# A change to a kernel

A Trainium2 kernel in Tile. Each change is traced through the code before it is run; then its result is given, and at the end why.

## The inputs

From the reference program:

~~~python
D_MODEL = 1024
BATCH = 1
SEQ = 256
DEPTH = 2
N_EVEN = (DEPTH + 1) // 2
N_ODD = DEPTH // 2
N_SUB = 3
D_FF = 2816
EPS = 1e-6
POOL_WINDOWS = (2, 4, 8, 16)
POOL_GROUPS = len(POOL_WINDOWS)
POOL_WIDTH = D_MODEL // 2
POOL_GROUP_DIM = POOL_WIDTH // POOL_GROUPS
DIFF_HEADS = 4
DIFF_HEAD_DIM = 64
DIFF_V_DIM = 2 * DIFF_HEAD_DIM
DIFF_QK_WIDTH = DIFF_HEADS * 2 * DIFF_HEAD_DIM
DIFF_WIDTH = DIFF_HEADS * DIFF_V_DIM
Q_BLOCK = 128
EVEN_IN = POOL_WIDTH + 2 * DIFF_QK_WIDTH + DIFF_WIDTH
EVEN_MIX = POOL_WIDTH + DIFF_WIDTH
MLSTM_HEADS = 4
MLSTM_QK_DIM = 128
MLSTM_V_DIM = 256
MLSTM_CHUNK = 128
MLSTM_QK_WIDTH = MLSTM_HEADS * MLSTM_QK_DIM
MLSTM_V_WIDTH = MLSTM_HEADS * MLSTM_V_DIM
ODD_IN = 2 * MLSTM_QK_WIDTH + 2 * MLSTM_V_WIDTH + 2 * MLSTM_HEADS
ODD_MIX = MLSTM_V_WIDTH
kernel_name = "hybrid_pool_diffattn_mlstm_macaron_adaln"
~~~

The reference program's inputs, by name, type and shape:

~~~text
x: float32 [1, 256, 1024]
c: float32 [1, 1024]
w_mod: float32 [2, 1024, 9216]
b_mod: float32 [2, 9216]
norm_g: float32 [2, 3, 1024]
w_ffn_gate: float32 [2, 2, 1024, 2816]
w_ffn_up: float32 [2, 2, 1024, 2816]
w_ffn_down: float32 [2, 2, 2816, 1024]
w_in_even: float32 [1, 1024, 2048]
w_pool: float32 [1, 4, 128, 128]
pool_scale: float32 [1, 512]
diff_lambda: float32 [1, 4, 64]
diff_subln_g: float32 [1, 128]
w_out_even: float32 [1, 1024, 1024]
w_in_odd: float32 [1, 1024, 3080]
b_gates_odd: float32 [1, 2, 4]
mlstm_norm_g: float32 [1, 1024]
w_out_odd: float32 [1, 1024, 1024]
final_g: float32 [1024]
~~~

## The kernel

This version passes the check below.

~~~python
from contextlib import ExitStack
import concourse.bass as bass
import concourse.tile as tile
from concourse import mybir
from concourse.masks import make_identity
from concourse._compat import with_exitstack
F32 = mybir.dt.float32
F32R = mybir.dt.float32r
AF = mybir.ActivationFunctionType
ALU = mybir.AluOpType
AX = mybir.AxisListType
P = 128
D = 1024
T = 256
KT = D // P
FF = 2816
NF = FF // P
DEPTH = 2
NSUB = 3
EPS = 1e-6
NEG = -1.0e30
CHUNK_UNITS = 16
HALF_UNITS = 8
WINDOWS = (2, 4, 8, 16)
LAMBDA_INIT = 0.2
NH = 4
XC = T + 2
def _blocks(text):
    return [(v[0], int(v[1])) for v in text.split()]
EVEN_IN_ORDER = _blocks("q0 k0 v0 q1 k1 v1 q2 k2 v2 q3 k3 v3 u3 u2 u1 u0")
EVEN_OFF = {"u": 0, "q": 4, "k": 8, "v": 12}
EVEN_OUT_K = (4, 5, 6, 3, 2, 7, 1, 0)
ODD_IN_ORDER = _blocks("k0 q0 v0 v1 k1 q1 v2 v3 k2 q2 v4 v5 k3 q3 v6 v7 o0 o1 o2 o3 o4 o5 o6 o7")
ODD_OFF = {"q": 0, "k": 4, "v": 8, "o": 16}
NSTART = 8
NEARLY = 5
CONST_BASE = 16512
RAW_PHASE, HIGH_PHASE, LOW_PHASE = 128, 448, 192
SKIP = 192
START_BLOCKS = [(f, i) for f in range(NSTART) for i in range(2)]
PACK, PACK2 = {}, {}
def _lay(d, items):
    o = 0
    for n, w in items:
        d[n] = (o, o + w)
        o += w
    return o
NPACK = _lay(PACK, (("norm_g", 48), ("final_g", 8), ("b_mod", 144), ("pool_scale", 4), ("subln_g", 1),
                    ("mlstm_g", 8), ("b_gates", 1)))
NPACK2 = _lay(PACK2, (("w_gates", 64), ("w_pool", 512), ("lam", 256)))
def sweep(blocks, ks, group=2, late=1):
    blocks, ks = list(blocks), list(ks)
    for b in blocks[:group]:
        for k in ks[:-late]:
            yield b, k
    for k in ks[-late:]:
        for b in blocks[:group]:
            yield b, k
    for b in blocks[group:]:
        for k in ks:
            yield b, k
def ffn_blocks():
    return [(f, i) for f in range(NF) for i in range(2)]
def ffn_sweep(first):
    if not first:
        yield from sweep(ffn_blocks(), range(KT))
        return
    for k in range(KT):
        for b in START_BLOCKS:
            yield b, k
    for b in ffn_blocks()[len(START_BLOCKS):]:
        for k in range(KT):
            yield b, k
def weight_units():
    units = []
    for l in range(DEPTH):
        for s in range(2):
            units += [((("gate", "up")[i], l, s), k, f) for (f, i), k in ffn_sweep(l == 0 and s == 0)]
            units += [(("down", l, s), f, n) for n, f in sweep(range(KT), range(NF))]
            if s == 1:
                continue
            if l % 2 == 0:
                units += [(("in_even", l // 2), k, EVEN_OFF[a] + i) for (a, i), k in sweep(EVEN_IN_ORDER, range(KT))]
                units += [(("out_even", l // 2), k, n) for n, k in sweep(range(KT), EVEN_OUT_K, 3, 2)]
            else:
                units += [(("in_odd", l // 2), k, ODD_OFF[a] + i) for (a, i), k in sweep(ODD_IN_ORDER, range(KT))]
                units += [(("out_odd", l // 2), k, n) for n, k in sweep(range(KT), range(KT), 4, 2)]
    return units
def mod_order():
    out = []
    for g in range(0, DEPTH * NSUB * 3, 3):
        norm = [(g + w) * KT + k for k in range(KT) for w in range(2)]
        out += norm
        if g:
            out[-2 * KT:-2 * KT] = [(g - 1) * KT + k for k in range(KT)]
    return out + [(DEPTH * NSUB * 3 - 1) * KT + k for k in range(KT)]
MOD_POINTS = ((8, 8), (41, 32), (72, 44), (104, 56), (124, 68), (145, 72))
def mod_schedule(nchunks):
    out = []
    for j in range(nchunks):
        v = 8.0 if j <= MOD_POINTS[0][0] else 72.0
        for (a, va), (b, vb) in zip(MOD_POINTS, MOD_POINTS[1:]):
            if a < j <= b:
                v = va + (vb - va) * (j - a) / (b - a)
        out.append(int(v + 1e-9))
    return out
@with_exitstack
def trunk_kernel(ctx: ExitStack, tc: tile.TileContext, xT, crow, pack, pack2, wst, mst, outT):
    nc = tc.nc
    nchunks = wst.shape[0]
    const = ctx.enter_context(tc.tile_pool(name="const", bufs=1))
    raw_pool = ctx.enter_context(tc.tile_pool(name="raw", bufs=5))
    wh_pool = ctx.enter_context(tc.tile_pool(name="wh", bufs=4))
    wl_pool = ctx.enter_context(tc.tile_pool(name="wl", bufs=4))
    tmp = ctx.enter_context(tc.tile_pool(name="tmp", bufs=2))
    small = ctx.enter_context(tc.tile_pool(name="small", bufs=2))
    skip = ctx.enter_context(tc.tile_pool(name="skip", bufs=1))
    hids = [ctx.enter_context(tc.tile_pool(name="hid0", bufs=23))]
    skip2 = ctx.enter_context(tc.tile_pool(name="skip2", bufs=1))
    hids.append(ctx.enter_context(tc.tile_pool(name="hid1", bufs=23)))
    ps_one = ctx.enter_context(tc.tile_pool(name="ps_one", bufs=8, space=bass.MemoryType.PSUM))
    uid = [0]
    def nm(s):
        uid[0] += 1
        return f"{s}_{uid[0]}"
    def one():
        return ps_one.tile([P, 512], F32, tag="one", name=nm("one"))
    turn = [0]
    def slot(dt=F32, i=None):
        if i is None:
            i = turn[0] = 1 - turn[0]
        return hids[i].tile([P, T], dt, tag="hid", name=nm("hid"))
    def slots():
        return slot(F32R, 0), slot(F32R, 1)
    def scol(n, w=1, bufs=None):
        kw = {} if bufs is None else {"bufs": bufs}
        return small.tile([P, w], F32, tag=n, name=nm(n), **kw)
    at = [CONST_BASE]
    def fixed(name, w, dt=F32, shape=None):
        at[0] += -(-w * 4 // 32) * 32
        return const.tile(shape or [P, w], dt, name=name)
    def fill(pool, w, name):
        if w:
            pool.tile([P, w // 4], F32, name=name)
    def up_to(phase, mod):
        w = (phase - at[0]) % mod
        at[0] += w
        fill(const, w, nm("fill"))
    modc, xh, xl = [], [], []
    for i in range(2 * KT):
        if i % 2 == 0:
            up_to(RAW_PHASE, 256)
        if i == KT:
            up_to(RAW_PHASE + 256, 512)
        (xh if i < KT else xl).append(fixed(f"x{i}", XC, F32R))
        if i % 2 == 1 and len(modc) < DEPTH * NSUB * 3:
            modc += [fixed(f"mod{len(modc) + j}", KT) for j in range(6)]
    mhalf = fixed("mhalf", 2)
    wgh = fixed("wgh", 64, F32R)
    up_to(HIGH_PHASE, 512)
    xs = [[fixed(f"xs{k}", T, F32R)] for k in range(KT)]
    wgl = fixed("wgl", 64, F32R)
    up_to(LOW_PHASE, 512)
    for k in range(KT):
        xs[k].append(fixed(f"xs{k}l", T, F32R))
    pk = fixed("pk", NPACK)
    pk2 = fixed("pk2", NPACK2)
    cact = fixed("cact", D)
    xa = fixed("xa", KT * T, shape=[P, KT, T])
    x = [xa[:, k, :] for k in range(KT)]
    rext = fixed("rext", XC)
    ident = fixed("ident", P)
    ones = fixed("ones", P)
    gc, hg = fixed("gc", 1), fixed("hg", KT)
    ghalf = fixed("ghalf", DEPTH * NSUB * 3 * KT)
    mask2 = fixed("mask2", P, F32R)
    identr = fixed("identr", P, F32R)
    maskT = fixed("maskT", P)
    tri = fixed("tri", P)
    band = fixed("band", len(WINDOWS) * 3 * P, shape=[P, len(WINDOWS), 3 * P])
    up_to(0, 512)
    fill(skip, SKIP, "skip")
    fill(skip2, (LOW_PHASE - HIGH_PHASE) % 512, "skip2")
    def pcol(n, i=0, w=1):
        if n in PACK:
            return pk[:, PACK[n][0] + i:PACK[n][0] + i + w]
        return pk2[:, PACK2[n][0] + i:PACK2[n][0] + i + w]
    cr = raw_pool.tile([P, 2048], F32, tag="raw", name="cr")[0:1, 0:D]
    nc.scalar.dma_start(cr, crow)
    nc.scalar.dma_start(pk, pack)
    for k in range(0, KT, 4):
        nc.sync.dma_start(xa[:, k:k + 4, :], xT[:, k:k + 4, :])
    nc.vector.memset(ones, 1.0)
    onesr = xs[KT - 1][1]
    nc.vector.tensor_copy(onesr, ones[:, 0:1].broadcast_to([P, T]))
    junk = scol("junk", 1)
    nc.scalar.activation(junk, ones[:, 0:1], AF.Silu)
    warm = one()
    def warm_up(n):
        for _ in range(n):
            tc.keep_in_program_order(nc.tensor.matmul(warm[:, 0:T], lhsT=onesr[:, 0:P], rhs=onesr, start=True,
                                                         stop=True))
    for i in range(2):
        ps = one()
        nc.tensor.matmul(ps, lhsT=ones[0:1, :], rhs=cr[:, i * 512:(i + 1) * 512], start=True, stop=True)
        nc.scalar.activation(cact[:, i * 512:(i + 1) * 512], ps, AF.Silu)
    nc.vector.memset(mhalf, -0.5)
    nc.vector.memset(rext[:, T:XC], 1.0)
    make_identity(nc, ident)
    def constants():
        m3 = tmp.tile([P, 2, 3 * P], F32, tag="sc", name="m3")[:, 0, 0:P]
        g = nc.gpsimd
        def band_mask(w, lo, n, b):
            m = band[:, b, lo:lo + n]
            yield lambda: g.affine_select(out=m, in_=m, pattern=[[1, n]], compare_op=ALU.is_ge, fill=0.0,
                                          base=0, channel_multiplier=-1)
            yield lambda: g.affine_select(out=m, in_=m, pattern=[[-1, n]], compare_op=ALU.is_ge, fill=0.0,
                                          base=w - 1, channel_multiplier=1)
            yield lambda: g.tensor_tensor(out=m[:, 0:P], in0=m[:, 0:P], in1=ident, op=ALU.subtract)
        yield lambda: g.memset(m3, 0.0)
        yield lambda: g.affine_select(out=m3, in_=m3, pattern=[[-1, P]], compare_op=ALU.is_ge, fill=NEG, base=0,
                                      channel_multiplier=1)
        yield lambda: g.tensor_copy(mask2, m3)
        yield lambda: g.tensor_copy(identr, ident)
        yield lambda: g.memset(maskT, 0.0)
        yield lambda: g.affine_select(out=maskT, in_=maskT, pattern=[[1, P]], compare_op=ALU.is_ge,
                                      fill=NEG, base=0, channel_multiplier=-1)
        yield lambda: g.memset(tri, 1.0)
        yield lambda: g.affine_select(out=tri, in_=tri, pattern=[[1, P]], compare_op=ALU.is_ge,
                                      fill=0.0, base=0, channel_multiplier=-1)
        for b, w in enumerate(WINDOWS):
            yield lambda: g.memset(band[:, b, :], 1.0 / w)
            for t in range(w - 1):
                yield lambda: g.memset(band[:, b, t:t + 1], 1.0 / (t + 1))
            for lo, n in ((0, T), (T, P)):
                yield from band_mask(w, lo, n, b)
    def constants_lane(behind):
        for i, piece in enumerate(constants()):
            with tc.issue_after(behind):
                piece()
            if i % 2:
                yield 4
        nc.sync.dma_start(pk2, pack2)
        yield 64
        nc.gpsimd.tensor_copy(wgh, pcol("w_gates", 0, 64))
        nc.gpsimd.tensor_tensor(out=wgl, in0=pcol("w_gates", 0, 64), in1=wgh.bitcast(F32), op=ALU.subtract)
    mod_sched = mod_schedule(nchunks)
    mods = mod_order()
    mod_done = [0]
    mod_wait = []
    def mod_chunk(parts=1):
        m = mod_done[0]
        mod_done[0] += 1
        r = raw_pool.tile([P, 2048], F32, tag="raw", name=nm("rawm"))
        w = 2048 // parts
        for i in range(parts):
            nc.sync.dma_start(r[:, i * w:(i + 1) * w], mst[m][:, i * w:(i + 1) * w])
        mod_wait.append((m, r))
    def mod_column(n):
        g = n // KT
        if g % 3 == 2 and (g // 3) % NSUB != 1:
            return 0.5, ghalf[:, n:n + 1]
        return 1.0, pcol("b_mod", n)
    def mod_sums(keep, sums=None):
        while len(mod_wait) > keep:
            m, r = mod_wait[0]
            if sums is None:
                mod_wait.pop(0)
            for i in range(2) if sums is None else range(sums):
                n = mods[2 * m + i]
                if n in mod_ready:
                    continue
                ri = r[:, i * D:(i + 1) * D]
                factor, first = mod_column(n)
                nc.vector.tensor_tensor_reduce(
                    out=ri, in0=ri, in1=cact, scale=factor, scalar=first,
                    op0=ALU.mult, op1=ALU.add, accum_out=modc[n // KT][:, n % KT:n % KT + 1])
                mod_ready[n] = True
            if sums is not None:
                return
    mod_ready = {}
    def mod_step(fresh):
        if mod_wait and mods[2 * mod_wait[0][0]] in mod_ready:
            mod_sums(len(mod_wait) - 1)
        elif mod_wait and fresh:
            mod_sums(0, 1)
    whs, wls, raws = {}, {}, {}
    loaded, split_done, unit_next = [0], [0], [0]
    look = [2]
    def load_half(i):
        c, sl = i // 2, slice((i % 2) * 1024, (i % 2 + 1) * 1024)
        if i % 2 == 0:
            raws[c] = raw_pool.tile([P, 2048], F32, tag="raw", name=nm("raww"))
            loaded[0] = c + 1
        nc.sync.dma_start(raws[c][:, sl], wst[c][:, sl])
    def high(i):
        whs[i] = wh_pool.tile([P, 1024], F32R, tag="wh", name=nm("wh"))
        nc.scalar.activation(whs[i], raws[i // 2][:, (i % 2) * 1024:(i % 2 + 1) * 1024], AF.Copy)
    def split_to(h):
        while split_done[0] <= min(h, 2 * nchunks - 1):
            i = split_done[0]
            split_done[0] += 1
            c = i // 2
            if loaded[0] <= c:
                while mod_done[0] < mod_sched[c]:
                    mod_chunk()
                raws[c] = raw_pool.tile([P, 2048], F32, tag="raw", name=nm("raww"))
                nc.sync.dma_start(raws[c], wst[c])
                loaded[0] = c + 1
            src = raws[c][:, (i % 2) * 1024:(i % 2 + 1) * 1024]
            if i not in whs:
                high(i)
            wls[i] = wl_pool.tile([P, 1024], F32R, tag="wl", name=nm("wl"))
            ins = nc.vector.tensor_tensor(out=wls[i], in0=src, in1=whs[i].bitcast(F32), op=ALU.subtract)
            with tc.issue_after(ins.ins):
                mod_step(i % 2 == 1)
    lanes = []
    def step(lane):
        try:
            lane[1] = unit_next[0] + next(lane[0])
        except StopIteration:
            lanes.remove(lane)
    def spawn(gen):
        lanes.append([gen, unit_next[0]])
        step(lanes[-1])
    def tick():
        for lane in list(lanes):
            if lane in lanes and lane[1] <= unit_next[0]:
                step(lane)
    def run_until(cond):
        while not cond():
            assert lanes
            for lane in list(lanes):
                if lane in lanes:
                    step(lane)
    def unit():
        u = unit_next[0]
        h = u // HALF_UNITS
        split_to(h + look[0])
        tick()
        unit_next[0] += 1
        sl = slice((u % HALF_UNITS) * P, (u % HALF_UNITS + 1) * P)
        return whs[h][:, sl], wls[h][:, sl]
    def mm3(out, r, start, stop, skip=False):
        wh, wl = unit()
        rh, rl = r
        nc.tensor.matmul(out, lhsT=wh, rhs=rh, start=start, stop=False, skip_group_check=skip)
        nc.tensor.matmul(out, lhsT=wl, rhs=rh, start=False, stop=False, skip_group_check=skip)
        nc.tensor.matmul(out, lhsT=wh, rhs=rl, start=False, stop=stop, skip_group_check=skip)
    def gemm(order, ks, rhs, out, done, early=()):
        ks = list(ks)
        for b, k in order:
            r = (xh[k], xl[k]) if b in early else rhs(k)
            mm3(out(b), r, k == ks[0], k == ks[-1])
            if k == ks[-1]:
                done(b)
    def need_mod(g, k0=0, k1=KT):
        while not all(g * KT + k in mod_ready for k in range(k0, k1)):
            mod_sums(len(mod_wait) - 1)
    A_cols = {}
    def mod_cols(l, s, k):
        if (l, s) not in A_cols:
            A_cols[(l, s)] = scol("acol", KT)
        g = (l * NSUB + s) * 3
        for w in range(2):
            need_mod(g + w, k, k + 1)
        a = A_cols[(l, s)][:, k:k + 1]
        nc.vector.scalar_tensor_tensor(out=a, in0=modc[g + 1][:, k:k + 1], scalar=1.0,
                                       in1=pcol("norm_g", (l * NSUB + s) * KT + k), op0=ALU.add, op1=ALU.mult)
        return a, modc[g][:, k:k + 1]
    stat = {}
    def square(k, eng, alone=False):
        if k == 0:
            stat["acc"], stat["sq"] = tmp.tile([P, XC], F32, tag="acc", name=nm("acc"))[:, 0:T], None
            nc.scalar.activation(stat["acc"], x[k], AF.Square)
            return
        sq = tmp.tile([P, T], F32, tag="sq", name=nm("sq"))
        nc.scalar.activation(sq, x[k], AF.Square)
        if alone:
            stat["sq"] = sq
        else:
            eng.tensor_tensor(out=stat["acc"], in0=stat["acc"], in1=sq, op=ALU.add)
    def prep_x(k, key):
        ak, bk = mod_cols(*key, k)
        bk = bk.broadcast_to([P, 2])
        nc.scalar.activation(xh[k][:, 0:T], x[k], AF.Copy, scale=ak)
        nc.vector.scalar_tensor_tensor(out=xl[k][:, 0:T], in0=x[k], scalar=ak, in1=xh[k][:, 0:T].bitcast(F32),
                                       op0=ALU.mult, op1=ALU.subtract)
        nc.vector.tensor_copy(xh[k][:, T:XC], bk)
        nc.vector.tensor_tensor(out=xl[k][:, T:XC], in0=bk, in1=xh[k][:, T:XC].bitcast(F32), op=ALU.subtract)
    def rstd_cols(ss, n, width, tag):
        v = scol(tag + "v", width)
        nc.vector.tensor_scalar(out=v, in0=ss, scalar1=1.0 / n, scalar2=EPS, op0=ALU.mult, op1=ALU.add)
        r = scol(tag + "r", width)
        nc.gpsimd.tensor_tensor(out=r, in0=v, in1=mhalf[:, 0:width], op=ALU.pow)
        return r
    def stats_sum():
        ps = one()
        for i in range(2):
            sl = slice(i * P, (i + 1) * P)
            parts = [v for v in (stat["acc"], stat["sq"]) if v is not None]
            for j, v in enumerate(parts):
                nc.tensor.matmul(ps[:, i:i + 1], lhsT=v[:, sl], rhs=ones[:, 0:1], start=j == 0,
                                 stop=j == len(parts) - 1)
        r = rstd_cols(ps[:, 0:2], D, 2, "n")
        stat["rcol"] = r
    def stats_bcast():
        ps = one()
        for i in range(2):
            nc.tensor.matmul(ps[:, i * P:(i + 1) * P], lhsT=stat["rcol"][:, i:i + 1].broadcast_to([P, P]), rhs=ident,
                             start=True, stop=True)
        return ps[:, 0:T]
    ready = {"stats": False, "wait": [], "x": -1}
    def stats_lane(wait, key, then=None):
        yield wait
        stats_sum()
        yield 7
        ps = stats_bcast()
        nc.scalar.activation(rext[:, 0:T], ps, AF.Copy)
        ready["stats"] = True
        for f in ready["wait"]:
            f()
        ready["wait"] = []
        if then is not None:
            then()
        shift = modc[(key[0] * NSUB + key[1]) * 3]
        for k in range(KT):
            yield 4
            norm_x(k, rext[:, 0:T], A_cols[key][:, k:k + 1], shift[:, k:k + 1], xs[k])
            ready["x"] = k
    def norm_x(k, r, a, b, to):
        xn = tmp.tile([P, T], F32, tag="sq", name=nm("xn"))
        nc.vector.scalar_tensor_tensor(out=xn, in0=x[k], scalar=a, in1=r, op0=ALU.mult, op1=ALU.mult)
        nc.scalar.activation(to[0], xn, AF.Identity, bias=b)
        nc.vector.scalar_tensor_tensor(out=to[1], in0=xn, scalar=b, in1=to[0].bitcast(F32),
                                       op0=ALU.add, op1=ALU.subtract)
    def normed(k):
        run_until(lambda: ready["x"] >= k)
        return xs[k]
    def after_stats(f):
        if ready["stats"]:
            f()
        else:
            ready["wait"].append(f)
    def residual(l, s, n, ps, nxt):
        nc.vector.scalar_tensor_tensor(out=x[n], in0=ps, scalar=modc[(l * NSUB + s) * 3 + 2][:, n:n + 1], in1=x[n],
                                       op0=ALU.mult, op1=ALU.add)
        if nxt is not None:
            prep_x(n, nxt)
            square(n, nc.gpsimd)
        else:
            square(n, nc.gpsimd, n == KT - 1)
            nc.scalar.activation(fin[:, n, :], x[n], AF.Copy, scale=pcol("final_g", n))
    def to_x(l, s, order, ks, rhs, nxt):
        outs = {}
        def out(n):
            if n not in outs:
                outs[n] = one()
            return outs[n][:, 0:T]
        def done(n):
            if n == 0:
                need_mod((l * NSUB + s) * 3 + 2)
            residual(l, s, n, outs.pop(n)[:, 0:T], nxt)
        gemm(order, ks, rhs, out, done)
    def swiglu(f, hs, gate, bias_g, up, bias_u):
        sg = tmp.tile([P, T], F32, tag="sg", name=nm("sg"))
        nc.scalar.activation(sg, gate, AF.Silu, bias=bias_g)
        h = tmp.tile([P, XC], F32, tag="h", name=nm("h"))[:, 0:T]
        nc.vector.scalar_tensor_tensor(out=h, in0=up, scalar=bias_u, in1=sg, op0=ALU.add, op1=ALU.mult)
        hh, hl = slots()
        nc.scalar.activation(hh[:, 0:T], h, AF.Copy)
        nc.gpsimd.tensor_tensor(out=hl[:, 0:T], in0=h, in1=hh[:, 0:T].bitcast(F32), op=ALU.subtract)
        hs[f] = (hh[:, 0:T], hl[:, 0:T])
    def ffn(l, s, nxt):
        hs, ts = {}, {}
        early = [b for b in ffn_blocks() if b[0] < NEARLY]
        def done(b):
            f, i = b
            if i == 0:
                return
            if b not in early:
                g, u = (ts.pop((f, i))[:, 0:T] for i in range(2))
                swiglu(f, hs, g, 0.0, u, 0.0)
                return
            def evac():
                t = tmp.tile([P, 2, XC], F32, tag="t", name=nm("t"))
                for i in range(2):
                    nc.vector.tensor_tensor(out=t[:, i, :], in0=ts.pop((f, i))[:, 0:XC], in1=rext, op=ALU.mult)
                swiglu(f, hs, t[:, 0, 0:T], t[:, 0, T:T + 1], t[:, 1, 0:T], t[:, 1, T:T + 1])
            after_stats(evac)
        def out(b):
            if b not in ts:
                ts[b] = one()
            return ts[b][:, 0:XC] if b in early else ts[b][:, 0:T]
        ready["stats"], ready["x"] = False, -1
        spawn(stats_lane(15, (l, s)))
        gemm(ffn_sweep(False), range(KT), normed, out, done, early)
        to_x(l, s, sweep(range(KT), range(NF)), range(NF), lambda f: hs[f], nxt)
    def first_ffn(nxt):
        hs, ts, xn = {}, {}, []
        mod_chunk(2)
        for i in range(2):
            load_half(i)
        acc, sq = [slot()[:, 0:T] for _ in range(2)], [slot()[:, 0:T] for _ in range(KT)]
        for k in range(KT):
            to = acc[0] if k == 0 else acc[1] if k == 4 else sq[k]
            if k in (2, 3, 5, 6, 7):
                nc.scalar.activation(to, x[k], AF.Square)
            else:
                nc.vector.tensor_tensor(out=to, in0=x[k], in1=x[k], op=ALU.mult)
            if k % 4:
                last = nc.vector.tensor_tensor(out=acc[k // 4], in0=acc[k // 4], in1=to, op=ALU.add)
                tc.keep_in_program_order(last)
        warm_up(8)
        pss = one()
        for j, v in enumerate(acc):
            for i in range(2):
                tc.keep_in_program_order(
                    nc.tensor.matmul(pss[:, i:i + 1], lhsT=v[:, i * P:(i + 1) * P], rhs=ones[:, 0:1],
                                     start=j == 0 and i == 0, stop=j == 1, skip_group_check=True))
            warm_up((2, 7)[j])
        v = scol("nv", 2)
        with tc.issue_after(last.ins):
            mod_sums(0, 1)
        nv = nc.vector.tensor_scalar(out=v, in0=pss[:, 0:2], scalar1=1.0 / D, scalar2=EPS, op0=ALU.mult, op1=ALU.add)
        tc.keep_in_program_order(nv)
        stat["rcol"] = scol("nr", 2)
        pw = nc.gpsimd.tensor_tensor(out=stat["rcol"], in0=v, in1=mhalf, op=ALU.pow)
        after = nc.vector.tensor_copy(scol("after", 2), stat["rcol"])
        tc.keep_in_program_order(after)
        with tc.issue_after(after.ins):
            mod_sums(0)
        psb = stats_bcast()
        warm_up(4)
        def bank(f):
            if f not in ts:
                ts[f] = one()
            return ts[f]
        def out(b):
            f, i = b
            return bank(f)[:, i * T:(i + 1) * T]
        def done(b):
            f, i = b
            if i == 1:
                t = ts.pop(f)
                swiglu(f, hs, t[:, 0:T], 0.0, t[:, T:2 * T], 0.0)
        order = list(ffn_sweep(True))
        nb = len(START_BLOCKS)
        nh = 2
        look[0] = 0
        for k in range(KT):
            if k:
                mod_chunk()
                mod_sums(0)
            while nh * HALF_UNITS < (k + 1) * nb:
                load_half(nh)
                nh += 1
            a, b = mod_cols(0, 0, k)
            xn.append(slot()[:, 0:T])
            if k == 0:
                for i in range(2):
                    high(i)
            xi = nc.vector.scalar_tensor_tensor(out=xn[k], in0=x[k], scalar=a, in1=psb if k == 0 else rext[:, 0:T],
                                                op0=ALU.mult, op1=ALU.mult)
            xc = nc.scalar.activation(xs[k][0], xn[k], AF.Identity, bias=b)
            if k == 0:
                tc.keep_in_program_order(xc)
                tc.keep_in_program_order(nc.scalar.activation(rext[:, 0:T], psb, AF.Copy))
                with tc.issue_after(xi.ins):
                    split_to(1)
            nc.vector.scalar_tensor_tensor(out=xs[k][1], in0=xn[k], scalar=b, in1=xs[k][0].bitcast(F32),
                                           op0=ALU.add, op1=ALU.subtract)
            split_to(((k + 1) * nb - 1) // HALF_UNITS)
            if k == 0:
                ws = [(out(b), unit(), b) for b, _ in order[0:nb]]
                for j in range(3):
                    for o, (wh, wl), b in ws:
                        tc.keep_in_program_order(
                            nc.tensor.matmul(o, lhsT=wl if j == 1 else wh, rhs=xs[0][j // 2],
                                             start=j == 0 and b[1] == 0, stop=False, skip_group_check=True))
                spawn(constants_lane(pw.ins))
                continue
            for b, _ in order[k * nb:(k + 1) * nb]:
                mm3(out(b), xs[k], False, k == KT - 1, True)
                if k == KT - 1:
                    done(b)
        look[0] = 2
        with tc.issue_after(xi.ins):
            nc.vector.tensor_scalar(out=ghalf, in0=pcol("b_mod", 0, 144), scalar1=0.5, scalar2=None, op0=ALU.mult)
            nc.vector.tensor_scalar(out=gc, in0=pcol("subln_g"), scalar1=1.0 - LAMBDA_INIT, scalar2=None, op0=ALU.mult)
            nc.vector.tensor_scalar(out=hg, in0=pcol("mlstm_g", 0, 8), scalar1=0.5, scalar2=None, op0=ALU.mult)
        gemm(order[KT * nb:], range(KT), lambda k: xs[k], out, done)
        to_x(0, 0, sweep(range(KT), range(NF)), range(NF), lambda f: hs[f], nxt)
    def split_y(src, col):
        yh, yl = slots()
        nc.scalar.activation(yh[:, 0:T], src, AF.Copy, scale=col)
        nc.vector.scalar_tensor_tensor(out=yl[:, 0:T], in0=src, scalar=col, in1=yh[:, 0:T].bitcast(F32),
                                       op0=ALU.mult, op1=ALU.subtract)
        return yh[:, 0:T], yl[:, 0:T]
    def in_proj(key, blocks, then, done):
        outs = {}
        early = blocks[:2 * NEARLY]
        def out(b):
            if b not in outs:
                outs[b] = one()
            return outs[b][:, 0:XC] if b in early else outs[b][:, 0:T]
        def evac(b):
            t = tmp.tile([P, XC], F32, tag="h", name=nm("ti"))
            nc.vector.tensor_tensor(out=t, in0=outs.pop(b)[:, 0:XC], in1=rext, op=ALU.mult)
            done(b, t[:, 0:T], t[:, T:T + 1])
        def landed(b):
            if b in early:
                after_stats(lambda: evac(b))
            else:
                done(b, outs.pop(b)[:, 0:T], 0.0)
        ready["stats"], ready["x"] = False, -1
        spawn(stats_lane(15, key, then))
        gemm(sweep(blocks, range(KT)), range(KT), normed, out, landed, early)
    def keep(src, bias):
        p = slot()
        nc.scalar.activation(p[:, 0:T], src, AF.Identity, bias=bias)
        return p
    def even_mixer(l, nxt):
        lamc = scol("lamc", 4)
        parts, vT, ys = {}, {}, {}
        def scalars():
            for i in range(2):
                la = pcol("lam", 128 * i, 64)
                nc.vector.tensor_tensor_reduce(
                    out=la, in0=la, in1=pcol("lam", 128 * i + 64, 64), scale=1.0, scalar=0.0,
                    op0=ALU.mult, op1=ALU.add, accum_out=lamc[:, i:i + 1])
            nc.scalar.activation(lamc[:, 0:2], lamc[:, 0:2], AF.Exp)
            nc.vector.tensor_tensor(out=lamc[:, 2:3], in0=lamc[:, 1:2], in1=lamc[:, 0:1], op=ALU.subtract)
            nc.vector.tensor_scalar(out=lamc[:, 3:4], in0=lamc[:, 2:3], scalar1=LAMBDA_INIT, scalar2=None,
                                    op0=ALU.subtract)
        def head(h):
            yield 8
            q, kk = parts.pop(("q", h)), parts.pop(("k", h))
            pp = [one(), one()]
            for c in range(2):
                rows = slice(64 * c, 64 * c + 64)
                nc.tensor.matmul(pp[c][:, 0:4 * P].rearrange("p (a b) -> p a b", b=2 * P)[:, :, 0:P], lhsT=identr,
                                 rhs=mask2.rearrange("p (a b) -> p a b", a=1).broadcast_to([P, 2, P]), start=True,
                                 stop=False, skip_group_check=True)
                nc.tensor.matmul(pp[c][:, 0:P], lhsT=q[rows, 0:P], rhs=kk[rows, 0:P], start=False, stop=True,
                                 skip_group_check=True)
                nc.tensor.matmul(pp[c][:, P:3 * P], lhsT=q[rows, P:T], rhs=kk[rows, 0:T], start=False, stop=True,
                                 skip_group_check=True)
            sc = tmp.tile([P, 2, 3 * P], F32, tag="sc", name=nm("sc"))
            cols = (slice(0, P), slice(P, 3 * P))
            mx, nb, sm, r = (small.tile([P, 2, 2], F32, tag=n, name=nm(n)) for n in ("mx", "nb", "sm", "rs"))
            for i in range(2):
                for c in range(2):
                    nc.vector.tensor_reduce(out=mx[:, i, c:c + 1], in_=pp[c][:, cols[i]], axis=AX.X, op=ALU.max)
            nc.vector.tensor_scalar(out=nb, in0=mx, scalar1=-0.125, scalar2=None, op0=ALU.mult)
            for i in range(2):
                for c in range(2):
                    nc.scalar.activation(sc[:, c, cols[i]], pp[c][:, cols[i]], AF.Exp, bias=nb[:, i, c:c + 1],
                                         scale=0.125, accum_out=sm[:, i, c:c + 1])
            nc.vector.reciprocal(r, sm)
            r1 = scol("r1", 2)
            nc.vector.tensor_scalar(out=r1, in0=r[:, :, 1], scalar1=lamc[:, 3:4], scalar2=None, op0=ALU.mult)
            for i in range(2):
                nc.scalar.activation(sc[:, 0, cols[i]], sc[:, 0, cols[i]], AF.Copy, scale=r[:, i, 0:1])
                nc.vector.scalar_tensor_tensor(out=sc[:, 0, cols[i]], in0=sc[:, 1, cols[i]], scalar=r1[:, i:i + 1],
                                               in1=sc[:, 0, cols[i]], op0=ALU.mult, op1=ALU.add)
            yield 28
            pt = one()
            for j in range(3):
                nc.tensor.transpose(out=pt[:, j * P:(j + 1) * P], in_=sc[:, 0, j * P:(j + 1) * P], identity=ident)
            aT = tmp.tile([P, 3 * P], F32, tag="aT", name=nm("aT"), bufs=3)
            nc.scalar.activation(aT, pt[:, 0:3 * P], AF.Copy)
            yield 12
            while h not in vT:
                yield 1
            po = one()
            nc.tensor.matmul(po[:, 0:P], lhsT=aT[:, 0:P], rhs=vT[h][:, 0:P], start=True, stop=True)
            nc.tensor.matmul(po[:, P:T], lhsT=aT[:, P:2 * P], rhs=vT[h][:, 0:P], start=True, stop=False)
            nc.tensor.matmul(po[:, P:T], lhsT=aT[:, 2 * P:3 * P], rhs=vT[h][:, P:T], start=False, stop=True)
            ss = scol("ss", 2)
            oq = slot()
            for i in range(2):
                sl = slice(i * P, (i + 1) * P)
                nc.scalar.activation(oq[:, sl], po[:, sl], AF.Square, accum_out=ss[:, i:i + 1])
            rr = rstd_cols(ss, P, 2, "h")
            for i in range(2):
                sl = slice(i * P, (i + 1) * P)
                nc.scalar.activation(oq[:, sl], po[:, sl], AF.Copy, scale=rr[:, i:i + 1])
            yield 12
            py = one()
            for i in range(2):
                sl = slice(i * P, (i + 1) * P)
                nc.tensor.transpose(out=py[:, sl], in_=oq[:, sl], identity=ident)
            ys[4 + h] = split_y(py[:, 0:T], gc)
        def turn_v(i):
            yield 12
            p = parts.pop(("v", i))
            pt = one()
            for j in range(2):
                nc.tensor.transpose(out=pt[:, j * P:(j + 1) * P], in_=p[:, j * P:(j + 1) * P], identity=ident)
            v = slot()
            nc.scalar.activation(v[:, 0:T], pt[:, 0:T], AF.Copy)
            yield 9
            vT[i] = v
        def pool_group(g, src, bias):
            u = keep(src, bias)
            yield 16
            pz = one()
            for i in range(2):
                sl = slice(i * P, (i + 1) * P)
                nc.tensor.matmul(pz[:, sl], lhsT=u[:, sl], rhs=pcol("w_pool", g * P, P), start=True, stop=True)
            z = slot()
            nc.scalar.activation(z[:, 0:T], pz[:, 0:T], AF.Copy)
            yield 18
            ps = one()
            nc.tensor.matmul(ps[:, 0:P], lhsT=z[:, 0:P], rhs=band[:, g, 0:P], start=True, stop=True)
            nc.tensor.matmul(ps[:, P:T], lhsT=z[:, 0:P], rhs=band[:, g, P:T], start=True, stop=False)
            nc.tensor.matmul(ps[:, P:T], lhsT=z[:, P:T], rhs=band[:, g, T:3 * P], start=False, stop=True)
            ys[g] = split_y(ps[:, 0:T], pcol("pool_scale", g))
        def done(blk, src, bias):
            kind, i = blk
            if kind == "u":
                spawn(pool_group(i, src, bias))
                return
            parts[blk] = keep(src, bias)
            if kind == "v":
                spawn(turn_v(i))
            if kind == "k":
                spawn(head(i))
        def rhs(k):
            run_until(lambda: k in ys)
            return ys[k]
        in_proj((l, 1), EVEN_IN_ORDER, scalars, done)
        to_x(l, 1, sweep(range(KT), EVEN_OUT_K, 3, 2), EVEN_OUT_K, rhs, nxt)
    def odd_mixer(l, nxt):
        st = {"ready": False, "dw": {}, "qw": {}}
        QS = 128.0 ** -0.5
        parts, ST, kTw, qp, hnT, ys = {}, {}, {}, {}, {}, {}
        def new(n):
            return small.tile([P, 2, 4], F32, tag=n, name=nm(n))
        def gates():
            yield 1
            pg = one()
            for k in range(KT):
                sl = slice(8 * k, 8 * k + 8)
                nc.tensor.matmul(pg[0:8, 0:XC], lhsT=wgh[:, sl], rhs=xh[k], start=k == 0, stop=False)
                nc.tensor.matmul(pg[0:8, 0:XC], lhsT=wgh[:, sl], rhs=xl[k], start=False, stop=False)
                nc.tensor.matmul(pg[0:8, 0:XC], lhsT=wgl[:, sl], rhs=xh[k], start=False, stop=k == KT - 1)
            gr = tmp.tile([P, XC], F32, tag="acc", name=nm("gr"))
            gb = small.tile([8, 1], F32, tag="gb", name=nm("gb"))
            nc.vector.tensor_tensor(out=gr[0:8, :], in0=pg[0:8, 0:XC], in1=rext[0:8, :], op=ALU.mult)
            nc.vector.tensor_tensor(out=gb, in0=gr[0:8, T:T + 1], in1=pcol("b_gates")[0:8, :], op=ALU.add)
            nc.scalar.activation(gr[0:8, 0:T], gr[0:8, 0:T], AF.Identity, bias=gb)
            yield 5
            pgt = one()
            for c in range(2):
                nc.tensor.transpose(out=pgt[:, 8 * c:8 * c + 8], in_=gr[0:8, c * P:(c + 1) * P],
                                    identity=ident[0:8, 0:8])
            g = small.tile([P, 2, 8], F32, tag="gt", name=nm("gt"))
            nc.vector.tensor_copy(g.rearrange("p a b -> p (a b)"), pgt[:, 0:16])
            f = g[:, :, 4:8]
            ab, e, u, d, ln, lf = (new(n) for n in ("ab", "e", "u", "d", "ln", "lf"))
            nc.scalar.activation(ab, f, AF.Abs)
            nc.scalar.activation(e, ab, AF.Exp, scale=-1.0)
            nc.vector.tensor_scalar(out=u, in0=e, scalar1=1.0, scalar2=None, op0=ALU.add)
            nc.scalar.activation(ln, u, AF.Ln)
            nc.vector.scalar_tensor_tensor(out=d, in0=u, scalar=-1.0, in1=e, op0=ALU.add, op1=ALU.subtract)
            nc.vector.reciprocal(u, u)
            nc.vector.tensor_tensor(out=d, in0=d, in1=u, op=ALU.mult)
            nc.vector.tensor_tensor(out=ln, in0=ln, in1=d, op=ALU.subtract)
            nc.vector.scalar_tensor_tensor(out=lf, in0=f, scalar=0.0, in1=ln, op0=ALU.min, op1=ALU.subtract)
            yield 24
            pc = one()
            nc.tensor.matmul(pc[:, 0:8], lhsT=tri, rhs=lf.rearrange("p a b -> p (a b)"), start=True, stop=True)
            b, col = new("bb"), new("col")
            nc.vector.tensor_copy(b.rearrange("p a b -> p (a b)"), pc[:, 0:8])
            nc.vector.tensor_tensor(out=col, in0=g[:, :, 0:4], in1=b, op=ALU.subtract)
            yield 5
            pr = one()
            for c in range(2):
                nc.tensor.transpose(out=pr[0:4, c * P:(c + 1) * P], in_=col[:, c, :], identity=ident)
                nc.tensor.transpose(out=pr[0:4, T + c * P:T + (c + 1) * P], in_=b[:, c, :], identity=ident)
            rw = tmp.tile([P, 2, XC], F32, tag="t", name=nm("rw")).rearrange("p a b -> p (a b)")[0:4, 0:512]
            nc.vector.tensor_copy(rw, pr[0:4, :])
            mr = small.tile([4, T], F32, tag="mr", name=nm("mr"), bufs=1)
            mp = small.tile([4, 1], F32, tag="mp", name=nm("mp"))
            zr = small.tile([4, P], F32, tag="zr", name=nm("zr"), bufs=1)
            nc.vector.memset(zr, NEG)
            nc.vector.tensor_tensor_scan(out=mr[:, 0:P], data0=rw[:, 0:P], data1=zr, initial=0.0,
                                         op0=ALU.max, op1=ALU.max)
            nc.vector.tensor_tensor(out=mp, in0=rw[:, T + P - 1:T + P], in1=mr[:, P - 1:P], op=ALU.add)
            nc.vector.tensor_tensor_scan(out=mr[:, P:T], data0=rw[:, P:T], data1=zr, initial=mp,
                                         op0=ALU.max, op1=ALU.max)
            dg = small.tile([4, 2, 4], F32, tag="dg4", name=nm("dg4"))
            nc.vector.tensor_scalar(out=dg[:, 0, :], in0=ident[0:4, 0:4], scalar1=mp, scalar2=None, op0=ALU.mult)
            nc.vector.tensor_scalar(out=dg[:, 1, :], in0=ident[0:4, 0:4], scalar1=mr[:, P - 1:P], scalar2=None,
                                    op0=ALU.mult)
            yield 14
            pm = one()
            nc.tensor.matmul(pm[:, 0:8], lhsT=ones[0:4, :], rhs=dg.rearrange("p a b -> p (a b)"),
                             start=True, stop=True)
            for c in range(2):
                nc.tensor.transpose(out=pm[:, 8 + 4 * c:12 + 4 * c], in_=mr[:, c * P:(c + 1) * P],
                                    identity=ident[0:4, 0:4])
            mc = small.tile([P, 4, 4], F32, tag="mc", name=nm("mc"))
            nc.vector.tensor_copy(mc.rearrange("p a b -> p (a b)"), pm[:, 0:16])
            thr, wc = new("thr"), scol("wc", 4)
            nc.vector.tensor_tensor(out=thr, in0=b, in1=mc[:, 2:4, :], op=ALU.add)
            nc.scalar.activation(thr, thr, AF.Exp, scale=-1.0)
            nc.vector.tensor_tensor(out=wc, in0=col[:, 0, :], in1=mc[:, 1, :], op=ALU.subtract)
            nc.scalar.activation(wc, wc, AF.Exp)
            nc.vector.tensor_scalar(out=wc, in0=wc, scalar1=QS, scalar2=None, op0=ALU.mult)
            for h in range(NH):
                pb4 = one()
                nc.tensor.matmul(pb4[:, 0:T], lhsT=ident[0:4, h:h + 1].broadcast_to([4, P]), rhs=mr,
                                 start=True, stop=True)
                dw, qw = slot(), slot()
                for c in range(2):
                    sl = slice(c * P, (c + 1) * P)
                    nc.vector.tensor_tensor(out=dw[:, sl], in0=maskT, in1=pb4[:, sl], op=ALU.subtract)
                    nc.scalar.activation(dw[:, sl], dw[:, sl], AF.Exp, bias=col[:, c, h:h + 1])
                nc.scalar.activation(qw[:, 0:P], pb4[:, P:T], AF.Exp, bias=mc[:, 0, h:h + 1], scale=-1.0)
                st["dw"][h], st["qw"][h] = dw, qw
                yield 6
            st["thr"], st["wc"], st["ready"] = thr, wc, True
        def head_qk(h):
            yield 10
            while not st["ready"]:
                yield 1
            yield 4 * h
            q, kk = parts.pop(("q", h)), parts.pop(("k", h))
            pq = one()
            ps, pt = pq[:, 0:T], pq[:, T:2 * T]
            for c in range(2):
                sl = slice(c * P, (c + 1) * P)
                nc.tensor.matmul(ps[:, sl], lhsT=kk[:, sl], rhs=q[:, sl], start=True, stop=True)
            s = slot()
            nc.vector.scalar_tensor_tensor(out=s[:, 0:T], in0=ps[:, 0:T], scalar=QS, in1=st["dw"].pop(h)[:, 0:T],
                                           op0=ALU.mult, op1=ALU.mult)
            nc.tensor.transpose(out=pt[:, 0:P], in_=kk[:, 0:P], identity=ident)
            kw, qw = slot(), slot()
            nc.scalar.activation(kw[:, 0:P], pt[:, 0:P], AF.Copy, scale=st["wc"][:, h:h + 1])
            nc.vector.tensor_tensor(out=qw[:, 0:P], in0=q[:, P:T], in1=st["qw"].pop(h)[:, 0:P], op=ALU.mult)
            yield 6
            ST[h], kTw[h], qp[h] = s, kw, qw
        def head_v(h):
            yield 9
            va = tmp.tile([P, 2, XC], F32, tag="t", name=nm("va"))
            pt = one().rearrange("p (a b) -> p a b", a=2)
            for c in range(2):
                for j in range(2):
                    nc.tensor.transpose(out=pt[:, c, j * P:(j + 1) * P],
                                        in_=parts[("v", 2 * h + j)][:, c * P:(c + 1) * P], identity=ident)
            nc.scalar.activation(va[:, :, 0:T], pt[:, :, 0:T], AF.Copy)
            nc.vector.memset(va[:, :, T:T + 1], 1.0)
            yield 6
            while h not in ST:
                yield 1
            NV = T + 1
            pc = one()
            nc.tensor.matmul(pc[:, 0:NV], lhsT=kTw[h][:, 0:P], rhs=va[:, 0, 0:NV], start=True, stop=True)
            cp = tmp.tile([P, XC], F32, tag="acc", name=nm("cp"))
            nc.scalar.activation(cp[:, 0:NV], pc[:, 0:NV], AF.Copy)
            yield 8
            num = [one(), one()]
            nc.tensor.matmul(num[0][:, 0:NV], lhsT=ST[h][:, 0:P], rhs=va[:, 0, 0:NV], start=True, stop=True)
            nc.tensor.matmul(num[1][:, 0:NV], lhsT=ST[h][:, P:T], rhs=va[:, 1, 0:NV], start=True, stop=False)
            nc.tensor.matmul(num[1][:, 0:NV], lhsT=qp[h][:, 0:P], rhs=cp[:, 0:NV], start=False, stop=True)
            r, ss = scol("dr", 2), scol("dss", 2)
            hq = [slot(), slot()]
            for c in range(2):
                nc.scalar.activation(r[:, c:c + 1], num[c][:, T:NV], AF.Abs)
            nc.vector.tensor_tensor(out=r, in0=r, in1=st["thr"][:, :, h], op=ALU.max)
            nc.vector.reciprocal(r, r)
            for c in range(2):
                nc.scalar.activation(hq[c][:, 0:T], num[c][:, 0:T], AF.Square, scale=r[:, c:c + 1],
                                     accum_out=ss[:, c:c + 1])
            rr = rstd_cols(ss, T, 2, "h")
            nc.vector.tensor_tensor(out=rr, in0=rr, in1=r, op=ALU.mult)
            for c in range(2):
                nc.scalar.activation(hq[c][:, 0:T], num[c][:, 0:T], AF.Copy, scale=rr[:, c:c + 1])
            yield 26
            pt = one().rearrange("p (a b) -> p a b", a=2)
            for j in range(2):
                for c in range(2):
                    nc.tensor.transpose(out=pt[:, j, c * P:(c + 1) * P], in_=hq[c][:, j * P:(j + 1) * P],
                                        identity=ident)
            for j in range(2):
                hn = slot()
                nc.scalar.activation(hn[:, 0:T], pt[:, j, 0:T], AF.Copy, scale=hg[:, 2 * h + j:2 * h + j + 1])
                hnT[2 * h + j] = hn
        def done(blk, src, bias):
            kind, i = blk
            if kind == "o":
                th = slot()
                nc.scalar.activation(th[:, 0:T], src, AF.Tanh, scale=0.5)
                spawn(gate_h(i, th))
                return
            parts[blk] = keep(src, bias)
            if kind == "q":
                spawn(head_qk(i))
            if kind == "v" and i % 2 == 1:
                spawn(head_v(i // 2))
        def gate_h(i, th):
            while i not in hnT:
                yield 1
            y = slot()[:, 0:T]
            nc.vector.scalar_tensor_tensor(out=y, in0=th[:, 0:T], scalar=1.0, in1=hnT[i][:, 0:T],
                                           op0=ALU.add, op1=ALU.mult)
            yh, yl = slots()
            nc.scalar.activation(yh[:, 0:T], y, AF.Copy)
            nc.vector.tensor_tensor(out=yl[:, 0:T], in0=y, in1=yh[:, 0:T].bitcast(F32), op=ALU.subtract)
            ys[i] = (yh[:, 0:T], yl[:, 0:T])
        def rhs(k):
            run_until(lambda: k in ys)
            return ys[k]
        in_proj((l, 1), ODD_IN_ORDER, lambda: spawn(gates()), done)
        to_x(l, 1, sweep(range(KT), range(KT), 4, 2), range(KT), rhs, nxt)
    fin = None
    for l in range(DEPTH):
        if l == 0:
            first_ffn((l, 1))
        else:
            ffn(l, 0, (l, 1))
        if l % 2 == 0:
            even_mixer(l, (l, 2))
        else:
            odd_mixer(l, (l, 2))
        last = l + 1 == DEPTH
        if last:
            fin = raw_pool.tile([P, KT, T], F32, tag="raw", name="fin")
        ffn(l, 2, None if last else (l + 1, 0))
    warm = one()
    def warm_end(n):
        for _ in range(n):
            tc.keep_in_program_order(nc.tensor.matmul(warm[:, 0:T], lhsT=xs[0][0][:, 0:P], rhs=xs[1][0], start=True,
                                                      stop=True))
    pss = one()
    for j, v in enumerate((stat["acc"], stat["sq"])):
        for i in range(2):
            tc.keep_in_program_order(
                nc.tensor.matmul(pss[:, i:i + 1], lhsT=v[:, i * P:(i + 1) * P], rhs=ones[:, 0:1],
                                 start=j == 0 and i == 0, stop=j == 1, skip_group_check=True))
        warm_end((6, 9)[j])
    stat["rcol"] = rstd_cols(pss[:, 0:2], D, 2, "n")
    ps = stats_bcast().rearrange("p (a t) -> p a t", a=1)
    nc.scalar.activation(rext[:, 0:T], ps[:, 0, :], AF.Copy)
    rb = rext[:, 0:T].rearrange("p (a t) -> p a t", a=1)
    for eng, src, k, w in ((nc.vector, ps, 0, 1), (nc.gpsimd, rb, 6, 2), (nc.vector, ps, 1, 2), (nc.vector, ps, 3, 2),
                           (nc.vector, ps, 5, 1)):
        eng.tensor_tensor(out=fin[:, k:k + w, :], in0=src.broadcast_to([P, w, T]), in1=fin[:, k:k + w, :], op=ALU.mult)
        nc.sync.dma_start(outT[:, k:k + w, :], fin[:, k:k + w, :])
def kernel(**inputs):
    import numpy as np
    import concourse.bacc as _bacc
    import concourse.tile as _tile
    from concourse.bass_utils import run_bass_kernel_spmd as _run
    a = {k: np.asarray(v) for k, v in inputs.items()}
    mats = {}
    for l in range(DEPTH):
        for s in range(2):
            mats[("gate", l, s)] = a["w_ffn_gate"][l, s]
            mats[("up", l, s)] = a["w_ffn_up"][l, s]
            mats[("down", l, s)] = a["w_ffn_down"][l, s]
    mats[("in_even", 0)] = a["w_in_even"][0]
    mats[("out_even", 0)] = a["w_out_even"][0]
    mats[("in_odd", 0)] = a["w_in_odd"][0]
    mats[("out_odd", 0)] = a["w_out_odd"][0]
    units = weight_units()
    nchunks = -(-len(units) // CHUNK_UNITS)
    wst = np.zeros((nchunks, P, CHUNK_UNITS, P), np.float32)
    for u, (m, r, c) in enumerate(units):
        wst[u // CHUNK_UNITS, :, u % CHUNK_UNITS, :] = mats[m][r * P:(r + 1) * P, c * P:(c + 1) * P]
    wst = wst.reshape(nchunks, P, CHUNK_UNITS * P)
    wm = a["w_mod"].transpose(0, 2, 1).reshape(DEPTH * 9 * KT, P, D)[mod_order()]
    mst = np.ascontiguousarray(wm.reshape(-1, 2, P, D).transpose(0, 2, 1, 3)).reshape(-1, P, 2 * D)
    def cols(v):
        return np.ascontiguousarray(v.reshape(-1, P).T)
    pack, pack2 = np.zeros((P, NPACK), np.float32), np.zeros((P, NPACK2), np.float32)
    def put(n, v):
        to, at = (pack, PACK[n]) if n in PACK else (pack2, PACK2[n])
        to[:, at[0]:at[1]] = v
    put("norm_g", cols(a["norm_g"]))
    put("final_g", cols(a["final_g"]))
    put("b_mod", cols(a["b_mod"]))
    put("pool_scale", cols(a["pool_scale"]))
    put("subln_g", cols(a["diff_subln_g"]))
    put("mlstm_g", cols(a["mlstm_norm_g"]))
    pack[:8, PACK["b_gates"][0]] = a["b_gates_odd"].reshape(8)
    put("w_gates", a["w_in_odd"][0][:, 3072:3080].reshape(KT, P, 8).transpose(1, 0, 2).reshape(P, 64))
    put("w_pool", a["w_pool"][0].transpose(1, 0, 2).reshape(P, 512))
    put("lam", np.broadcast_to(a["diff_lambda"].reshape(1, 256), (P, 256)))
    arrays = {
        "xT": np.ascontiguousarray(a["x"][0].T.reshape(KT, P, T).transpose(1, 0, 2)),
        "crow": np.ascontiguousarray(a["c"].reshape(1, D)),
        "pack": pack, "pack2": pack2, "wst": wst, "mst": mst,
    }
    nc = _bacc.Bacc("TRN2", target_bir_lowering=False, num_devices=1)
    args = [nc.dram_tensor(n, v.shape, F32, kind="ExternalInput").ap() for n, v in arrays.items()]
    args.append(nc.dram_tensor("outT", (P, KT, T), F32, kind="ExternalOutput").ap())
    with _tile.TileContext(nc) as tc:
        trunk_kernel(tc, *args)
    r = _run(nc, [arrays], core_ids=[0])
    o = np.asarray(r.results[0]["outT"])
    return np.ascontiguousarray(o.transpose(1, 0, 2).reshape(D, T).T).reshape(1, T, D)
~~~

## The check

Each version is built for the chip and then run in the instruction-level simulator with its race detector on. The run must end, and the outputs must be finite and agree with the reference within bounds. A version can fail by a data race, a semaphore race, a deadlock, NaN or inf, wrong values, a read of memory that it has not written, or a refusal by the build. The simulator fills memory that was never written with NaN and refuses most reads of bytes that still belong to an earlier tile. Tile gives a tile its slot at its first write; tiles of one tag take their slots in the order in which the code first writes them, while other ready work may be reordered; a deadlock over slots is found when the kernel is built.

## Change 1, to the kernel above

~~~diff
--- before.py
+++ after.py
@@ -94,7 +94,7 @@
         if g:
             out[-2 * KT:-2 * KT] = [(g - 1) * KT + k for k in range(KT)]
     return out + [(DEPTH * NSUB * 3 - 1) * KT + k for k in range(KT)]
-MOD_POINTS = ((8, 8), (41, 32), (72, 44), (104, 56), (124, 68), (145, 72))
+MOD_POINTS = ((8, 8), (41, 32), (72, 45), (111, 63), (124, 68), (145, 72))
 def mod_schedule(nchunks):
     out = []
     for j in range(nchunks):
@@ -234,16 +234,17 @@
                 yield lambda: g.memset(band[:, b, t:t + 1], 1.0 / (t + 1))
             for lo, n in ((0, T), (T, P)):
                 yield from band_mask(w, lo, n, b)
-    def constants_lane(behind):
-        for i, piece in enumerate(constants()):
-            with tc.issue_after(behind):
+    def all_constants():
+        nc.sync.dma_start(pk2, pack2)
+        yield from constants()
+        yield lambda: nc.gpsimd.tensor_copy(wgh, pcol("w_gates", 0, 64))
+        yield lambda: nc.gpsimd.tensor_tensor(out=wgl, in0=pcol("w_gates", 0, 64), in1=wgh.bitcast(F32),
+                                              op=ALU.subtract)
+    pieces = all_constants()
+    def some_constants(behind, n=5):
+        with tc.issue_after(behind):
+            for _, piece in zip(range(n), pieces):
                 piece()
-            if i % 2:
-                yield 4
-        nc.sync.dma_start(pk2, pack2)
-        yield 64
-        nc.gpsimd.tensor_copy(wgh, pcol("w_gates", 0, 64))
-        nc.gpsimd.tensor_tensor(out=wgl, in0=pcol("w_gates", 0, 64), in1=wgh.bitcast(F32), op=ALU.subtract)
     mod_sched = mod_schedule(nchunks)
     mods = mod_order()
     mod_done = [0]
@@ -469,8 +470,9 @@
         nc.vector.scalar_tensor_tensor(out=h, in0=up, scalar=bias_u, in1=sg, op0=ALU.add, op1=ALU.mult)
         hh, hl = slots()
         nc.scalar.activation(hh[:, 0:T], h, AF.Copy)
-        nc.gpsimd.tensor_tensor(out=hl[:, 0:T], in0=h, in1=hh[:, 0:T].bitcast(F32), op=ALU.subtract)
+        low = nc.gpsimd.tensor_tensor(out=hl[:, 0:T], in0=h, in1=hh[:, 0:T].bitcast(F32), op=ALU.subtract)
         hs[f] = (hh[:, 0:T], hl[:, 0:T])
+        return low
     def ffn(l, s, nxt):
         hs, ts = {}, {}
         early = [b for b in ffn_blocks() if b[0] < NEARLY]
@@ -543,7 +545,9 @@
             f, i = b
             if i == 1:
                 t = ts.pop(f)
-                swiglu(f, hs, t[:, 0:T], 0.0, t[:, T:2 * T], 0.0)
+                low = swiglu(f, hs, t[:, 0:T], 0.0, t[:, T:2 * T], 0.0)
+                if f >= NSTART:
+                    some_constants(low.ins)
         order = list(ffn_sweep(True))
         nb = len(START_BLOCKS)
         nh = 2
@@ -578,7 +582,6 @@
                         tc.keep_in_program_order(
                             nc.tensor.matmul(o, lhsT=wl if j == 1 else wh, rhs=xs[0][j // 2],
                                              start=j == 0 and b[1] == 0, stop=False, skip_group_check=True))
-                spawn(constants_lane(pw.ins))
                 continue
             for b, _ in order[k * nb:(k + 1) * nb]:
                 mm3(out(b), xs[k], False, k == KT - 1, True)
~~~

### Trace

1. Hunks, in order.
 - `MOD_POINTS`: two knots move, to (72, 45) and (111, 63). This changes when `mod_chunk` takes a `raw` slot (tag "raw", 5 slots).
 - `constants_lane` becomes the generator `all_constants` plus `some_constants`. Touched: `pk2`, the m3 tile (tmp tag "sc"), `mask2`, `identr`, `maskT`, `tri`, `band`, `wgh`, `wgl`.
 - `swiglu` now returns its GpSimd subtract.
 - `first_ffn.done` issues five pieces behind that subtract for f >= 8.
 - The `spawn(constants_lane(pw.ins))` line goes.

2. Mod schedule, sizes. Units are 4×(352+176) + 128 + 64 + 192 + 64 = 2560, so 160 chunks of 16. Mod columns are 18 groups × 8 = 144, two per chunk, so 72 mod chunks. The schedule ends at 72 for j >= 145, so `mst[m]` stays in range (m at most 71).

3. Could a mod column now arrive too late? `need_mod` would call `mod_sums(-1)` on an empty list and index `mod_wait[0]`. Comparing old and new:
 - j=72: 44 against 45.
 - j=104: 56 against 45 + 18·32/39 = 59.8.
 - j=111: 60.2 against 63.
 - j=120: 65.6 against 66.5.
 - j=124 and later: equal. For 41 < j < 72 the new line has slope 13/31 against 12/31 from the same start.

 The new value is nowhere below the old, so at every point of the code at least as many mod chunks have been requested, and `need_mod` finds its columns no later. That question closes on these counts.

4. Could arriving earlier hold too many `raw` slots? The steepest changed slope is 18/39 = 0.46 and the steepest overall is 24/33 = 0.73, so the floor rises by at most 1 per weight chunk. Retirement: at odd half i, `mod_sums(0, 1)` handles the head's first column; at the next even half the head is "in mod_ready" and `mod_sums(len(mod_wait) - 1)` pops it. That is one mod chunk per weight chunk, above the arrival rate, so no backlog builds. Worst order of first writes: m, w_c, m+1, w_c+1, then the last read of m. Four tiles are live against 5 slots. The readers of w_c are the ACT copy and the DVE subtract, both traced before the pop, so no reader sits behind a slot it must free.

5. `fin` also takes tag "raw". The last feed-forward starts at unit 2032 (chunk 127), and its down part at unit 2384 (chunk 149). `fin` is first written there by `residual`, after j=145 when no more mod chunks arrive. The region from 124 on is unchanged. `modc` tiles are one per group, fixed, so earlier sums overwrite nothing. `ghalf` is first needed by group 2, in mod chunks 8 and later, and its write is traced before the gemm that splits chunk 8; the changed knots lie well past that.

6. Are all pieces emitted? Fixed part of `constants()`: m3 memset, select, two copies, maskT two, tri two = 8. Per window: 1 + (w-1) + 6 = w+6, so 8+10+14+22 = 54. With `wgh` and `wgl` the total is 64. `done` with i == 1 and f in 8..21 is called 14 times, 5 pieces each, room for 70. The thirteenth call (f=20) covers pieces 61..65, so all 64 are out.

7. Does `zip` lose a piece at the end of each call? `zip(range(n), pieces)` pulls from the range first; when the range is exhausted it stops without touching `pieces`. The sixth piece therefore remains for the next call. With the arguments reversed one piece per call would vanish; the written order avoids that.

8. Late binding: lambdas close over `b`, `w`, `t`, `m`. Each `piece()` runs before the generator is advanced, so at the first call `m3` is the live tile, at a middle call `b`/`t` hold the current window, and at the last `wgh`/`wgl` use no loop variable. No stale closure.

9. Who writes `pk2` before its first read? The first `next(pieces)` runs `nc.sync.dma_start(pk2, pack2)` ahead of the first memset, at f=8. Readers under that name: `wgh`/`wgl` at f=20, `pcol("lam", …)` in `scalars`, and `w_pool` in `pool_group`, both in the even mixer. All are traced later, so the tracked read-after-write dependency puts a completion wait before them. The DMA is on the sync engine, so `issue_after(low.ins)` adds no edge to it; none is needed, since `pk2` is a fixed tile with no earlier access.

10. Who writes `mask2`, `identr`, `band`, `maskT`, `tri`, `wgh` before use? First users outside the pieces: `head` and `pool_group` in `even_mixer`, `gates` in `odd_mixer`, all traced after `first_ffn` returns. The pieces read `ident`, written by `make_identity` at the start. m3 is the first "sc" tile, as before, with its last read `tensor_copy(mask2, m3)` in the first call; the tag has 2 slots and `head` comes later.

11. Could the edge behind `low` make a cycle? `low` waits for `h`, `hh` and a hid1 slot. Slots are freed by ACT, DVE and PE reads of the opening squares, `xn` and `acc`; none of those waits for a constant piece. Inside GpSimd the next f's `low` may queue behind five pieces, and they wait only on `ident`, on each other and, near the end, on the `pk2` load. That load waits for nothing on GpSimd beyond issue order on the sync queue, whose earlier raw loads are freed by ACT/DVE readers.

12. GpSimd chains such as memset, `affine_select`, subtract on `band` stay on equal partitions, so the Trainium skill's caution about one Q7 core reading what another wrote does not arise; there are no PSUM operands. Operands and dtypes are the same instructions as before.

13. Removed lane: `spawn`, `tick` and `run_until` otherwise see an empty `lanes` during `first_ffn`. `run_until` asserts only in `normed` and the mixers' `rhs`, after `spawn(stats_lane…)`. In `first_ffn` the rhs is `lambda k: xs[k]`, so the assert is not reached. `pw` is now merely unused. `swiglu` callers in `ffn` ignore the return.

14. Weighing: no step found a fault. The riskiest new access is the `wgh` copy reading `pk2`, formerly set 64 units after the load; it is closed by the `dma_start(pk2, pack2)` at the head of `all_constants`, traced first and tracked. The second risk, raw slots, closes on the arrival rate of step 4. The forecast is that the version should pass.

Verdict before the run: it passes the check (chance of passing: 95 in 100).

### Result

The version passed the check. It also gave the right result on a Trainium2 chip.

## Why change 1 passed

A near version read memory that it had not written, or went out of bounds:

~~~text
RuntimeError: Attempt to read data for sbuf tensor band_161 (id: 73) accessed memory that's uninitialized
~~~

From that version to this one:

~~~diff
--- before.py
+++ after.py
@@ -235,17 +235,15 @@
             for lo, n in ((0, T), (T, P)):
                 yield from band_mask(w, lo, n, b)
-    pieces = []
+    def all_constants():
+        nc.sync.dma_start(pk2, pack2)
+        yield from constants()
+        yield lambda: nc.gpsimd.tensor_copy(wgh, pcol("w_gates", 0, 64))
+        yield lambda: nc.gpsimd.tensor_tensor(out=wgl, in0=pcol("w_gates", 0, 64), in1=wgh.bitcast(F32),
+                                              op=ALU.subtract)
+    pieces = all_constants()
     def some_constants(behind, n=5):
-        if not pieces:
-            nc.sync.dma_start(pk2, pack2)
-            pieces.extend(constants())
-            pieces.append(lambda: nc.gpsimd.tensor_copy(wgh, pcol("w_gates", 0, 64)))
-            pieces.append(lambda: nc.gpsimd.tensor_tensor(out=wgl, in0=pcol("w_gates", 0, 64), in1=wgh.bitcast(F32),
-                                                          op=ALU.subtract))
-            pieces.append(None)
         with tc.issue_after(behind):
-            for _ in range(n):
-                if pieces[0] is not None:
-                    pieces.pop(0)()
+            for _, piece in zip(range(n), pieces):
+                piece()
     mod_sched = mod_schedule(nchunks)
     mods = mod_order()
~~~

The easiest place to break was the late binding of the lambdas in `constants()`. `g.memset(band[:, b, :], 1.0 / w)` and `g.memset(band[:, b, t:t + 1], 1.0 / (t + 1))` look up `b`, `w` and `t` when called. `for _, piece in zip(range(n), pieces):` over a generator keeps this right: each piece runs before the generator is advanced, so `b` is still that piece's window.

The near version ran `pieces.extend(constants())`, which exhausts the generator before any piece runs. By then `b` is 3, `w` is 16 and `t` is 14, so every band memset writes window 3. `band_mask` is different: `m = band[:, b, lo:lo + n]` is evaluated as the generator advances, so its `affine_select` reads the proper windows 0, 1 and 2, which nothing has written. That matches the message, `sbuf tensor band_161 ... uninitialized`. The message does not name the instruction; likely it is the first `affine_select` on window 0. The deciding rule is Python's closure lookup, read from the code; that the simulator reports unwritten bytes is from the message.

The earlier `constants_lane` was protected in the same way: its loop called `piece()` on each item before drawing the next.

The trace in hindsight. The forecast was right. Step 8 decided it: "Each `piece()` runs before the generator is advanced" is exactly what the near version lacked. Recounted: 2560 units, 160 chunks, 72 mod chunks; 8 + 54 + 2 = 64 pieces against 14 × 5 = 70; schedule values 59.8 against 56 and 63 against 60.2. The pass settles, for this build and run, the doubts over `raw` slots in step 4 and a cycle behind `low` in step 11. The chip run is reported right as well. Step 14 ranked the `pk2` read and the raw slots as the riskiest and left out the closure, where the near version actually broke.

To carry over. When generated lambdas that close over loop variables are re-scheduled, check whether each is called before the generator is advanced; collecting them into a list first makes every call use the last loop values, while a value bound only once, in a generator call of its own, like `m` in each `band_mask` call, stays correct.
